# Attention-head pipeline beside the input projections: steps from the probability transpose onwards moved one chunk later on the tensor, scalar and vector engines

A Trainium2 kernel in raw Bass, reviewed for correctness before it was run.

## The reference

~~~python
import math
import jax, jax.numpy as jnp
from jax import lax
import numpy as np
D_MODEL = 2048
BATCH = 1
SEQ = 256
DEPTH = 1
N_MEM = 256
D_MIX = D_MODEL
D_CONV = 3 * D_MIX // 8
D_POOL = 3 * D_MIX // 8
D_XATT = D_MIX // 4
CONV_HEAD_DIM = 128
CONV_HEADS = D_CONV // CONV_HEAD_DIM
CONV_WIDTH = 3
POOL_WINDOWS = (2, 4, 8, 16)
POOL_GROUPS = len(POOL_WINDOWS)
POOL_GROUP_DIM = D_POOL // POOL_GROUPS
XATT_HEADS = 4
XATT_HEAD_DIM = D_XATT // XATT_HEADS
D_FF = ((8 * D_MODEL // 3 + 255) // 256) * 256
FFN_CONV_WIDTH = 3
D_IN = 3 * D_CONV + D_POOL + D_XATT
EPS = 1e-6
def rmsnorm(x, g):
    xf = x.astype(jnp.float32)
    y = xf * lax.rsqrt(jnp.mean(xf * xf, axis=-1, keepdims=True) + EPS)
    return (y * g.astype(jnp.float32)).astype(x.dtype)
def causal_dwconv(u, w):
    k = w.shape[0]
    s = u.shape[1]
    up = jnp.pad(u, ((0, 0), (k - 1, 0), (0, 0)))
    out = w[k - 1] * u
    for j in range(k - 1):
        out = out + w[j] * up[:, j:j + s]
    return out
def causal_pool_minus_self(v):
    s = v.shape[1]
    vf = v.astype(jnp.float32)
    c = jnp.pad(jnp.cumsum(vf, axis=1), ((0, 0), (1, 0), (0, 0), (0, 0)))
    t = jnp.arange(s, dtype=jnp.float32)[None, :, None]
    outs = []
    for g, k in enumerate(POOL_WINDOWS):
        cg = c[:, :, g]
        hi = cg[:, 1:]
        lo = jnp.pad(cg[:, :s + 1 - k], ((0, 0), (k - 1, 0), (0, 0)))
        cnt = jnp.minimum(t + 1.0, float(k))
        outs.append((hi - lo) / cnt - vf[:, :, g])
    return jnp.stack(outs, axis=2).astype(v.dtype)
def first_inputs(seed: int = 0) -> dict:
    key = jax.random.key(seed)
    ks = jax.random.split(key, 18)
    f32 = jnp.float32
    nrm = lambda k, shape, scale: (jax.random.normal(k, shape, f32) * scale)
    gain = lambda k, shape: 1.0 + 0.05 * jax.random.normal(k, shape, f32)
    L = DEPTH
    return {
        "x": jax.random.normal(ks[0], (BATCH, SEQ, D_MODEL), f32),
        "mem": jax.random.normal(ks[1], (BATCH, N_MEM, D_MODEL), f32),
        "g_mix": gain(ks[2], (L, D_MODEL)),
        "g_mem": gain(ks[3], (L, D_MODEL)),
        "w_in": nrm(ks[4], (L, D_MODEL, D_IN), D_MODEL ** -0.5),
        "conv_w": nrm(ks[5], (L, CONV_WIDTH, D_CONV), CONV_WIDTH ** -0.5),
        "pool_w": nrm(ks[6], (L, POOL_GROUPS, POOL_GROUP_DIM, POOL_GROUP_DIM), POOL_GROUP_DIM ** -0.5),
        "pool_scale": gain(ks[7], (L, D_POOL)),
        "w_kv": nrm(ks[8], (L, D_MODEL, 2 * D_XATT), D_MODEL ** -0.5),
        "w_out": nrm(ks[9], (L, D_MIX, D_MODEL), D_MIX ** -0.5),
        "g_ffn": gain(ks[10], (L, D_MODEL)),
        "w_up": nrm(ks[11], (L, D_MODEL, 2 * D_FF), D_MODEL ** -0.5),
        "ffn_conv_w": nrm(ks[12], (L, FFN_CONV_WIDTH, 2 * D_FF), FFN_CONV_WIDTH ** -0.5),
        "ffn_conv_b": nrm(ks[13], (L, 2 * D_FF), 0.01),
        "w_down": nrm(ks[14], (L, D_FF, D_MODEL), D_FF ** -0.5),
        "g_final": gain(ks[15], (D_MODEL,)),
    }
def first_block(x, mem, g_mix, g_mem, w_in, conv_w, pool_w, pool_scale, w_kv, w_out,
              g_ffn, w_up, ffn_conv_w, ffn_conv_b, w_down, g_final):
    b, s, _ = x.shape
    split_pts = [D_CONV, 2 * D_CONV, 3 * D_CONV, 3 * D_CONV + D_POOL]
    att_scale = 1.0 / math.sqrt(XATT_HEAD_DIM)
    for l in range(DEPTH):
        h = rmsnorm(x, g_mix[l])
        z = h @ w_in[l]
        cb, cc, cx, pv, q = jnp.split(z, split_pts, axis=-1)
        conv_out = cb * causal_dwconv(cc * cx, conv_w[l])
        pooled = causal_pool_minus_self(pv.reshape(b, s, POOL_GROUPS, POOL_GROUP_DIM))
        pool_out = jnp.einsum('bsgc,gcd->bsgd', pooled, pool_w[l]).reshape(b, s, D_POOL)
        pool_out = pool_out * pool_scale[l]
        m = rmsnorm(mem, g_mem[l])
        kv = m @ w_kv[l]
        k, v = jnp.split(kv, 2, axis=-1)
        k = k.reshape(b, N_MEM, XATT_HEADS, XATT_HEAD_DIM)
        v = v.reshape(b, N_MEM, XATT_HEADS, XATT_HEAD_DIM)
        qh = q.reshape(b, s, XATT_HEADS, XATT_HEAD_DIM)
        scores = jnp.einsum('bshd,bmhd->bhsm', qh, k).astype(jnp.float32) * att_scale
        probs = jax.nn.softmax(scores, axis=-1).astype(x.dtype)
        att = jnp.einsum('bhsm,bmhd->bshd', probs, v).reshape(b, s, D_XATT)
        mix = jnp.concatenate([conv_out, pool_out, att], axis=-1)
        x = x + mix @ w_out[l]
        h = rmsnorm(x, g_ffn[l])
        u = causal_dwconv(h @ w_up[l], ffn_conv_w[l]) + ffn_conv_b[l]
        gate, val = jnp.split(u, 2, axis=-1)
        x = x + (jax.nn.silu(gate) * val) @ w_down[l]
    return rmsnorm(x, g_final)
HEAD_DIM = 128
MIX_WIDTH = D_MODEL
A_HEADS = MIX_WIDTH // (2 * HEAD_DIM)
B_HEADS = MIX_WIDTH // (2 * HEAD_DIM)
A_WIDTH = A_HEADS * HEAD_DIM
B_WIDTH = B_HEADS * HEAD_DIM
DIFF_DIM = HEAD_DIM // 2
IN_WIDTH = 3 * A_WIDTH + 3 * B_WIDTH
DILATED_CONFIGS = ((128, 1), (512, 4), (2048, 16))
ROPE_THETA = 500000.0
ROPE_FRACTION = 4
D_FF_2 = ((-(-8 * D_MODEL // 3) + 255) // 256) * 256
Q_BLOCK = 128
RMS_EPS = 1e-6
SUBLN_EPS = 1e-5
NEG_INF = -1e30
def rmsnorm_2(x, g, eps=RMS_EPS):
    xf = x.astype(jnp.float32)
    y = xf * lax.rsqrt(jnp.mean(xf * xf, axis=-1, keepdims=True) + eps)
    return (y * g.astype(jnp.float32)).astype(x.dtype)
def rope_tables(seq, rot_dim):
    inv_freq = ROPE_THETA ** (-jnp.arange(0, rot_dim, 2, dtype=jnp.float32) / rot_dim)
    ang = jnp.arange(seq, dtype=jnp.float32)[:, None] * inv_freq[None, :]
    return jnp.cos(ang), jnp.sin(ang)
def rope(x, cos, sin):
    r2 = cos.shape[-1]
    shape = (x.shape[1],) + (1,) * (x.ndim - 3) + (r2,)
    c, s = cos.reshape(shape), sin.reshape(shape)
    x1, x2 = x[..., :r2], x[..., r2:2 * r2]
    return jnp.concatenate([x1 * c - x2 * s, x2 * c + x1 * s, x[..., 2 * r2:]], axis=-1).astype(x.dtype)
def dilated_branch(q, k, v, dil, half):
    B, S, H, Dh = q.shape
    L = S // dil
    nb = -(-L // half)
    Lp = nb * half
    def by_residue(a):
        return a.reshape(B, L, dil, H, Dh).transpose(0, 2, 3, 1, 4)
    qs = jnp.pad(by_residue(q), ((0, 0), (0, 0), (0, 0), (0, Lp - L), (0, 0))).reshape(B, dil, H, nb, half, Dh)
    kpad = ((0, 0), (0, 0), (0, 0), (half, Lp - L + half), (0, 0))
    kp = jnp.pad(by_residue(k), kpad).reshape(B, dil, H, nb + 2, half, Dh)
    vp = jnp.pad(by_residue(v), kpad).reshape(B, dil, H, nb + 2, half, Dh)
    def band(a):
        return jnp.concatenate([a[:, :, :, :-2], a[:, :, :, 1:-1], a[:, :, :, 2:]], axis=4)
    kb, vb = band(kp), band(vp)
    s = jnp.einsum('brhnqe,brhnke->brhnqk', qs, kb, preferred_element_type=jnp.float32) * (Dh ** -0.5)
    blk = jnp.arange(nb)[:, None, None]
    qa = jnp.arange(half)[None, :, None]
    kj = jnp.arange(3 * half)[None, None, :]
    kpos = blk * half - half + kj
    dist = kj - half - qa
    mask = (jnp.abs(dist) <= half) & (kpos >= 0) & (kpos < L)
    s = jnp.where(mask, s, NEG_INF)
    m = jnp.max(s, axis=-1, keepdims=True)
    p = jnp.exp(s - m)
    den = jnp.sum(p, axis=-1)
    o = jnp.einsum('brhnqk,brhnke->brhnqe', p, vb.astype(jnp.float32)) / den[..., None]
    lse = m[..., 0] + jnp.log(den)
    o = o.reshape(B, dil, H, Lp, Dh)[:, :, :, :L].transpose(0, 3, 1, 2, 4).reshape(B, S, H, Dh)
    lse = lse.reshape(B, dil, H, Lp)[:, :, :, :L].transpose(0, 3, 1, 2).reshape(B, S, H)
    return o, lse
def dilated_attention(q, k, v):
    outs, lses = [], []
    for window, dil in DILATED_CONFIGS:
        o, lse = dilated_branch(q, k, v, dil, window // (2 * dil))
        outs.append(o)
        lses.append(lse)
    w = jax.nn.softmax(jnp.stack(lses, axis=0), axis=0)
    return jnp.einsum('gbsh,gbshe->bshe', w, jnp.stack(outs, axis=0))
def diff_attention(q, k, v, lam):
    B, S, H, _, d = q.shape
    nqb = S // Q_BLOCK
    qb = q.reshape(B, nqb, Q_BLOCK, H, 2, d).transpose(1, 0, 3, 4, 2, 5)
    kt = k.transpose(0, 2, 3, 1, 4)
    vt = v.transpose(0, 2, 1, 3)
    def one_block(qblk):
        s = jnp.einsum('bhcqe,bhcke->bhcqk', qblk, kt, preferred_element_type=jnp.float32) * (d ** -0.5)
        p = jax.nn.softmax(s, axis=-1)
        a = p[:, :, 0] - lam * p[:, :, 1]
        return jnp.einsum('bhqk,bhke->bhqe', a, vt.astype(jnp.float32))
    o = lax.map(one_block, qb)
    return o.transpose(1, 0, 3, 2, 4).reshape(B, S, H, 2 * d)
def second_inputs(seed: int = 0) -> dict:
    key = jax.random.key(seed)
    ks = jax.random.split(key, 11)
    f32 = jnp.float32
    def dense(k, shape):
        return jax.random.normal(k, shape, f32) * (shape[-2] ** -0.5)
    def gain(k, shape):
        return 1.0 + 0.02 * jax.random.normal(k, shape, f32)
    return {
        'x': jax.random.normal(ks[0], (BATCH, SEQ, D_MODEL), f32),
        'norm_attn': gain(ks[1], (DEPTH, D_MODEL)),
        'w_in': dense(ks[2], (DEPTH, D_MODEL, IN_WIDTH)),
        'lambda_qk': 0.1 * jax.random.normal(ks[3], (DEPTH, 4, DIFF_DIM), f32),
        'subln': gain(ks[4], (DEPTH, 2 * DIFF_DIM)),
        'w_out': dense(ks[5], (DEPTH, MIX_WIDTH, D_MODEL)),
        'norm_ffn': gain(ks[6], (DEPTH, D_MODEL)),
        'w_gate': dense(ks[7], (DEPTH, D_MODEL, D_FF_2)),
        'w_up': dense(ks[8], (DEPTH, D_MODEL, D_FF_2)),
        'w_down': dense(ks[9], (DEPTH, D_FF_2, D_MODEL)),
        'norm_final': gain(ks[10], (D_MODEL,)),
    }
def second_block(x, norm_attn, w_in, lambda_qk, subln, w_out, norm_ffn, w_gate, w_up, w_down, norm_final):
    B, S, _ = x.shape
    cos_a, sin_a = rope_tables(S, HEAD_DIM // ROPE_FRACTION)
    cos_b, sin_b = rope_tables(S, DIFF_DIM // ROPE_FRACTION)
    splits = [A_WIDTH, 2 * A_WIDTH, 3 * A_WIDTH, 3 * A_WIDTH + B_WIDTH, 3 * A_WIDTH + 2 * B_WIDTH]
    for l in range(DEPTH):
        h = rmsnorm_2(x, norm_attn[l])
        proj = h @ w_in[l]
        qa, ka, va, qb, kb, vb = jnp.split(proj, splits, axis=-1)
        qa = rope(qa.reshape(B, S, A_HEADS, HEAD_DIM), cos_a, sin_a)
        ka = rope(ka.reshape(B, S, A_HEADS, HEAD_DIM), cos_a, sin_a)
        va = va.reshape(B, S, A_HEADS, HEAD_DIM)
        ya = dilated_attention(qa, ka, va).astype(x.dtype).reshape(B, S, A_WIDTH)
        lam_init = 0.8 - 0.6 * math.exp(-0.3 * l)
        lq = lambda_qk[l].astype(jnp.float32)
        lam = jnp.exp(jnp.sum(lq[0] * lq[1])) - jnp.exp(jnp.sum(lq[2] * lq[3])) + lam_init
        qb = rope(qb.reshape(B, S, B_HEADS, 2, DIFF_DIM), cos_b, sin_b)
        kb = rope(kb.reshape(B, S, B_HEADS, 2, DIFF_DIM), cos_b, sin_b)
        vb = vb.reshape(B, S, B_HEADS, 2 * DIFF_DIM)
        yb = diff_attention(qb, kb, vb, lam)
        yb = (rmsnorm_2(yb, subln[l], SUBLN_EPS) * (1.0 - lam_init)).astype(x.dtype).reshape(B, S, B_WIDTH)
        x = x + jnp.concatenate([ya, yb], axis=-1) @ w_out[l]
        h = rmsnorm_2(x, norm_ffn[l])
        x = x + (jax.nn.silu(h @ w_gate[l]) * (h @ w_up[l])) @ w_down[l]
    return rmsnorm_2(x, norm_final)
def setup_inputs(seed=0):
    out = dict(first_inputs(seed))
    for name, value in second_inputs(seed + 1).items():
        if name != "x":
            out[name + "_2"] = value
    return out
def reference(
    x, mem, g_mix, g_mem, w_in, conv_w, pool_w, pool_scale, w_kv, w_out, g_ffn, w_up,
    ffn_conv_w, ffn_conv_b, w_down, g_final, norm_attn_2, w_in_2, lambda_qk_2, subln_2, w_out_2,
    norm_ffn_2, w_gate_2, w_up_2, w_down_2, norm_final_2,
):
    x = first_block(
        x, mem, g_mix, g_mem, w_in, conv_w, pool_w, pool_scale, w_kv, w_out, g_ffn, w_up,
        ffn_conv_w, ffn_conv_b, w_down, g_final,
    )
    return second_block(
        x, norm_attn_2, w_in_2, lambda_qk_2, subln_2, w_out_2, norm_ffn_2, w_gate_2, w_up_2,
        w_down_2, norm_final_2,
    )
_drawn_inputs = setup_inputs
def setup_inputs(seed=0):
    import zlib
    import numpy as np
    out = dict(_drawn_inputs(seed))
    spreads = {}
    factors = {'g_mem': 8.0,
     'ffn_conv_b': 5.265,
     'norm_attn_2': 2.68,
     'subln_2': 5.867,
     'norm_ffn_2': 4.275,
     'norm_final_2': 2.761}
    for name, (base, spread) in spreads.items():
        noise = np.random.default_rng([zlib.crc32(name.encode()), seed]).standard_normal(out[name].shape)
        drawn = base * np.exp(spread * noise) if base else spread * noise
        out[name] = __import__('jax').numpy.asarray(drawn.astype(out[name].dtype))
    for name, factor in factors.items():
        out[name] = (out[name] * factor).astype(out[name].dtype)
    return out
~~~

## The kernel before

This version passed the check below.

Parts that the change does not touch are left out, as marked.

~~~python
import math
from contextlib import ExitStack
import numpy as np
import concourse.bass as bass
from concourse import mybir
F32, F32R = mybir.dt.float32, mybir.dt.float32r
ACT, ALU, AX = mybir.ActivationFunctionType, mybir.AluOpType, mybir.AxisListType
P = 128
S = 256
D = 2048
KT = D // P
FF = 5632
FT = FF // P
N_HEADS_X = 4
N_HEADS_A = 8
N_HEADS_B = 8
RING = 4
CHUNK_K = 4
PAIR = 2 * P
LOOKAHEAD = 3
WINDOWS = (2, 4, 8, 16)
GROUP = 192
PAD = max(WINDOWS)
ROT_A, ROT_B = 32, 16
LAM_INIT = 0.8 - 0.6 * math.exp(-0.3 * 0)
EPS, SUBLN_EPS = 1e-6, 1e-5
Z_CB, Z_CC, Z_CX, Z_PV, Z_Q, Z_K, Z_V = 0, 6, 12, 18, 24, 28, 32
Z_INVCNT, Z_POOLW = 36, 40
POOL_BLOCKS = [(h, a, b) for h in range(2) for b in range(3) for a in range(3) if abs(a - b) < 2]
POOL_PARTS = [[(0, 128, 0)], [(0, 64, 0), (64, 128, 1)], [(0, 128, 1)],
# ... lines 31 to 56 left out
HEADS_AT = {2: [(0, "v")], 3: [(0, "q")], 4: [(0, "k")], 5: [(0, "w"), (1, "v")], 6: [(1, "q")], 7: [(1, "k")], 8: [(1, "w")]}
POOL_AT = {4: 0, 5: 1, 6: 2, 7: 3, 9: 4, 10: 5}
CONV_AT = {8: 0, 11: 1, 13: 2}
POOL_MM_AT = 12
# ... lines 61 to 101 left out
def build(nc, xT, memT, w_kv, w_in, w_out, w_up, w_down, w_in_2, w_out_2, w_up_2, w_gate_2, w_down_2,
          gains, conv_w, pool_w, pool_scale, ffn_conv_w, ffn_conv_b, lambda_qk, subln,
          ident_c, logc_c, ropea_c, ropeb_c, invcnt_c, outT):
    PH = phases()
    by_name = {ph.name: ph for ph in PH}
    ctx = ExitStack()
    with ctx:
        def sem(name):
            return ctx.enter_context(nc.semaphore(name))
        def sb(name, shape, dt=F32):
            return ctx.enter_context(nc.sbuf_tensor(name, shape, dt))
# ... lines 113 to 148 left out
        with ExitStack() as mixer:
            z = mixer.enter_context(nc.sbuf_tensor("z", [P, 48, S], F32))
            mixs = mixer.enter_context(nc.sbuf_tensor("mixs", [P, KT, 2, S], F32R))
            sc = mixer.enter_context(nc.sbuf_tensor("sc", [P, 2, 2, 2, S], F32))
        acts = sb("acts", [P, FT, 2, S], F32R)
        proj = ctx.enter_context(nc.psum_tensor("proj", [P, 4, 512], F32))
        misc = ctx.enter_context(nc.psum_tensor("misc", [P, 4, 512], F32))
# ... lines 156 to 181 left out
        N_BLOCK, N_FINAL = 3, 6
# ... lines 183 to 196 left out
        POOLW_LOADS = 16 * (1 + sum(max(a * P, g * GROUP) < min((a + 1) * P, (g + 1) * GROUP) and
# ... lines 198 to 204 left out
        NORMS = len(norms) + 1
# ... lines 206 to 239 left out
        def _(sp):
# ... lines 241 to 251 left out
            for ph in PH:
                if ph.name == "kv":
# ... lines 254 to 260 left out
                    for i in range(1, ph.pairs // 2):
                        load_pair(ph, i, 0)
                        load_pair(ph, i, 1)
                elif ph.name == "in1":
                    for n in range(ph.pairs):
                        load_pair(ph, n // 2, n % 2, n)
                elif ph.name == "in2":
                    with sp.Fori(1, ph.pairs // 6 + 1) as turn:
                        for m in range(6):
# ... lines 270 to 279 left out
        def _(pe):
            def project_pair(ph, i, a, first=False, at=None):
                q, mv = 2 * i + a, moving[ph.name]
                for c in range(ph.chunks):
# ... lines 284 to 291 left out
                    if first and ph.name == "out1":
                        pe.wait_ge(mixs_ready, 8 + 5 + c // 3)
                        pe.wait_ge(heads_done, N_HEADS_X)
                    elif first and ph.name == "out2":
                        pe.wait_ge(heads_done, N_HEADS_X + N_HEADS_A + N_HEADS_B - (2 if c < 3 else 0))
                    elif first:
                        ready, before, each = inputs[ph.name]
                        pe.wait_ge(ready, before + each * (c + 1))
# ... lines 300 to 305 left out
                            hi, lo = w_hi[:, s, kk, P * j:P * j + P], w_lo[:, s, kk, P * j:P * j + P]
                            nc.tensor.matmul(out, hi, mv[:, k, 0, :], start=(c == 0 and kk == 0), stop=False)
                            nc.tensor.matmul(out, hi, mv[:, k, 1, :], start=False, stop=False)
                            last = nc.tensor.matmul(out, lo, mv[:, k, 0, :], start=False, stop=(c == ph.chunks - 1 and kk == CHUNK_K - 1))
                    last.then_inc(chunk_used, 1)
            def token_sums(n, sums, sums_g=None):
                pe.wait_ge(ssum_ready, n)
                for out, s in ((stat, sums), (stat_g, sums_g)):
                    if s is not None:
                        nc.tensor.matmul(out, ones[:], s[:, 0, :], start=True, stop=False)
                        last = nc.tensor.matmul(out, ones[:], s[:, 1, :], start=False, stop=True)
                last.then_inc(stat_done, 1)
            def pool_products():
                pe.wait_ge(poolw_loaded, POOLW_LOADS)
                for t in range(6):
                    h, b = divmod(t, 3)
                    blocks = [(n, a) for n, (hh, a, bb) in enumerate(POOL_BLOCKS) if (hh, bb) == (h, b)]
                    pe.wait_ge(pooled_ready, 6)
                    out = misc[:, t // 2, S * (t % 2):S * (t % 2) + S]
                    for m, (n, a) in enumerate(blocks):
                        last = nc.tensor.matmul(out, poolw[:, n, :], z[:, Z_PV + 3 * h + a, :], start=(m == 0), stop=(m == len(blocks) - 1))
                    if t % 2:
                        last.then_inc(pool_mm_done, 1)
            def score(hd, h):
                n = hd.number(h)
                if hd.kind == "X":
                    pe.wait_ge(bank_free, by_name["in1"].pair0 + hd.t + 1)
                else:
                    pe.wait_ge(roped, 2 * (hd.t - 1))
                if not (isinstance(n, int) and n == 0):
                    pe.wait_ge(scores_read, n)
                rows = P // hd.comps
                for c in range(hd.comps):
                    for t in range(2):
                        last = nc.tensor.matmul(scores[:, c, t, :], z[rows * c:rows * c + rows, hd.zq + h, P * t:P * t + P],
                                                z[rows * c:rows * c + rows, hd.zk + h, :], start=True, stop=True)
                last.then_inc(scored, 1)
            def turn_v(hd):
                if hd.kind != "X":
                    pe.wait_ge(bank_free, by_name["in2"].pair0 + 3 * (hd.t - 1))
                if not (isinstance(hd.t, int) and hd.t == 0):
                    pe.wait_ge(probs_copied, 2 * hd.t)
                for h in range(2):
                    for m in range(2):
                        last = nc.tensor.transpose(v_ps[:, h, m, :], z[:, hd.zv + h, P * m:P * m + P], ident[:])
                last.then_inc(v_turned, 1)
            def turn_probs(hd, h):
                n = hd.number(h)
                pe.wait_ge(probs_ready, n + 1)
                if h == 0:
                    pe.wait_ge(v_copied, hd.t + 1)
                else:
                    pe.wait_ge(probs_copied, n)
                for m in range(2):
                    for t in range(2):
                        last = nc.tensor.transpose(probs_t[:, m, P * t:P * t + P], sc[:, h, 0, t, P * m:P * m + P], ident[:])
                last.then_inc(probs_turned, 1)
            def weigh(hd, h):
                n = hd.number(h)
                pe.wait_ge(probs_copied, n + 1)
                if h == 1 and hd.kind == "B":
                    pe.wait_ge(att_root_ready, hd.sub + 1)
                elif not (isinstance(n, int) and n == 0):
                    pe.wait_ge(heads_done, n)
                for m in range(2):
                    last = nc.tensor.matmul(o_ps, v_sb[:, h, m, :], pT[:, m, :], start=(m == 0), stop=(m == 1))
                last.then_inc(attended, 1)
            def head_sums(hd, h):
                pe.wait_ge(att_sq_ready, hd.sub + h + 1)
                nc.tensor.matmul(head_stat, ones[:], ysq, start=True, stop=True).then_inc(att_stat_done, 1)
            def heads_step(hd, part, c):
                if (part, c) == ("v", 3):
                    score(hd, 0)
                if (part, c) == ("q", 1):
                    score(hd, 1)
                if (part, c) == ("q", 2):
                    turn_v(hd)
                if (part, c) == ("k", 0):
                    turn_probs(hd, 0)
                if (part, c) == ("k", 2):
                    weigh(hd, 0)
                    turn_probs(hd, 1)
                if hd.kind == "B":
                    if (part, c) == ("w", 0):
                        head_sums(hd, 0)
                    if (part, c) == ("w", 2):
                        weigh(hd, 1)
                    if (part, c) == ("x", 0):
                        head_sums(hd, 1)
                elif (part, c) == ("w", 1):
                    weigh(hd, 1)
            def last_heads_step(c):
                a, b = heads_a(3), heads_b(3)
                if c == 0:
                    head_sums(b, 1)
                    score(a, 1)
                    turn_v(a)
                if c == 1:
                    turn_probs(a, 0)
                if c == 2:
                    weigh(a, 0)
                    turn_probs(a, 1)
                if c == 3:
                    weigh(a, 1)
            pe.wait_ge(consts_ready, 1)
            for ph in PH:
                place = {"in1": 0, "in2": (0, 0), "out2": "tail"}.get(ph.name)
                project_pair(ph, 0, 0, first=True, at=place)
                if ph.name in norms:
                    token_sums(norms.index(ph.name) + 1, a_gate if ph.name == "kv" else ssum,
                               ssum_g if ph.name == "in2" else None)
                if ph.name == "in1":
                    pe.wait_ge(tables_loaded, 16 * (len(tables) - 1))
                    for n in range(1, ph.pairs):
                        project_pair(ph, n // 2, n % 2, at=n)
                elif ph.name == "in2":
                    for m in range(1, 6):
                        project_pair(ph, m // 2, m % 2, at=(m, 0))
                    with pe.Fori(1, ph.pairs // 6) as g:
                        for m in range(6):
                            project_pair(ph, 3 * g + m // 2, m % 2, at=(m, g))
                else:
                    project_pair(ph, 0, 1)
                    with pe.Fori(1, ph.pairs // 2) as i:
                        project_pair(ph, i, 0)
                        project_pair(ph, i, 1)
            token_sums(NORMS, ssum)
        @block.scalar
        def _(act):
            def split_hi(ph, i, a, c):
                if (at := ahead(ph, 2 * i + a, c)) is None:
                    return
                q, c = at
                s = c % RING
                act.wait_ge(raw_loaded[s], 16 * (ph.slot0[s] + q * ph.slot_uses[s] + c // RING + 1))
                wait_slot(act, ph, q, c, chunk_used)
                nc.scalar.activation(w_hi[:, s, :, :], raw[:, s, :, :], ACT.Copy).then_inc(hi_ready, 1)
            def norm_input(src, tile, dst, row):
                nc.scalar.activation(sq[:], src, ACT.Square)
                for j in range(2):
                    last = nc.scalar.activation(dst[:, bass.ds(tile + j, 1), 0, :], src[:, j:j + 1, :], ACT.Copy,
                                                scale=gain[:, row, bass.ds(tile + j, 1)])
                last.then_inc(res_hi_ready, 1)
            def prepare(n, src, loaded, dst, row, sq_free):
                act.wait_ge(loaded[n // 2], 16)
                if sq_free is not None:
                    act.wait_ge(*sq_free)
                norm_input(src[:, 2 * n:2 * n + 2, :], 2 * n, dst, row)
            def root(n):
                act.wait_ge(stat_done, n)
                nc.scalar.activation(rt[:], stat, ACT.Sqrt, bias=eps[:, 0:1], scale=1.0 / D).then_inc(root_ready, 1)
            def leave(stage, ph, i, a, at=None):
                q = 2 * i + a
                if stage == 0 and q_is(i, a, 0) and ph.name in norms:
                    root(norms.index(ph.name) + 1)
                    if ph.name == "in2":
                        act.wait_ge(mean_g_ready, 1)
                        nc.scalar.activation(rt[:], sq_g[:, 0, :], ACT.Sqrt, bias=eps[:, 0:1], scale=1.0 / D).then_inc(root_ready, 1)
                if stage == 0 and ph.kind in ("res", "res2", "last"):
                    act.wait_ge(bank_free, ph.pair0 + q + 1)
                    if ph.kind == "res2":
                        for j in range(2):
                            nc.scalar.activation(sq_g[:, j:j + 1, :], x[:, bass.ds(2 * q + j, 1), :], ACT.Square,
                                                 scale=gain[:, N_BLOCK, bass.ds(2 * q + j, 1)])
                    if ph.kind != "last":
                        norm_input(x[:, bass.ds(2 * q, 2), :], 2 * q, xs, gain_row[ph.name])
                    else:
                        nc.scalar.activation(sq[:], x[:, bass.ds(2 * q, 2), :], ACT.Square).then_inc(res_hi_ready, 1)
                if ph.kind == "ffn" and stage == 0:
                    act.wait_ge(bank_free, ph.pair0 + q + 1)
                    dst = (a_gate, a_val)[a]
                    for j in range(2):
                        t = a * FT + 2 * i + j
                        last = nc.scalar.activation(dst[:, j, :], u[:, j, 2:2 + S], ACT.Identity,
                                                    bias=fcb[:, bass.ds(t, 1)], scale=fcw[:, 2, bass.ds(t, 1)])
                    last.then_inc(tap2_ready, 1)
                if ph.kind in ("ffn", "glu") and a == 0 and stage == 2:
                    if ph.kind == "ffn":
                        act.wait_ge(taps_ready, q + 2)
                    else:
                        act.wait_ge(bank_free, ph.pair0 + q + 1)
                    nc.scalar.activation(silu[:], a_gate[:], ACT.Silu).then_inc(silu_ready, 1)
                if ph.kind in ("ffn", "glu") and a == 1 and stage == 3:
                    act.wait_ge(prod_ready, ph.glu0 + i + 1)
                    nc.scalar.activation(acts[:, bass.ds(2 * i, 2), 0, :], a_val[:], ACT.Copy).then_inc(act_hi_ready, 1)
            def conv_tap(t):
                act.wait_ge(conv_g_ready, t + 1)
                for j in range(2):
                    last = nc.scalar.activation(silu[:, j, :], u[:, j, 2:2 + S], ACT.Copy, scale=cw[:, 2, 2 * t + j:2 * t + j + 1])
                last.then_inc(conv_tap_ready, 1)
            def conv_hi(t):
                act.wait_ge(conv_p_ready, t + 1)
                nc.scalar.activation(mixs[:, Z_CB + 2 * t:Z_CB + 2 * t + 2, 0, :], silu[:], ACT.Copy).then_inc(conv_hi_ready, 1)
            def pool_out():
                for m in range(3):
                    act.wait_ge(pool_mm_done, m + 1)
                    for j in range(2):
                        t = 2 * m + j
                        last = nc.scalar.activation(mixs[:, 6 + t, 0, :], misc[:, m, S * j:S * j + S], ACT.Copy, scale=pscale[:, t:t + 1])
                    last.then_inc(pool_hi_ready, 1)
            def copy_v(hd):
                act.wait_ge(v_turned, hd.t + 1)
                if not (isinstance(hd.t, int) and hd.t == 0):
                    act.wait_ge(attended, 2 * hd.t)
                nc.scalar.activation(v_sb[:], v_ps, ACT.Copy).then_inc(v_copied, 1)
            def exps(hd, h):
                act.wait_ge(max_ready, hd.number(h) + 1)
                for c in range(hd.comps):
                    for t in range(2):
                        m = 2 * c + t
                        last = nc.scalar.activation(sc[:, h, c, t, :], sc[:, h, c, t, :], ACT.Exp, bias=neg_max[:, h, m:m + 1],
                                                    scale=1.0, accum_out=den[:, h, m:m + 1])
                last.then_inc(exp_ready, 1)
            def copy_probs(hd, h):
                n = hd.number(h)
                act.wait_ge(probs_turned, n + 1)
                if not (isinstance(n, int) and n == 0):
                    act.wait_ge(attended, n)
                nc.scalar.activation(pT[:], probs_t, ACT.Copy).then_inc(probs_copied, 1)
            def head_out(hd, h):
                n = hd.number(h)
                act.wait_ge(attended, n + 1)
                if hd.kind != "B":
                    nc.scalar.activation(mixs[:, bass.ds(hd.mix + h, 1), 0, :], o_ps.unsqueeze(1), ACT.Copy).then_inc(att_hi_ready, 1)
                    return
                act.wait_ge(heads_done, n)
                nc.scalar.activation(y_sb, o_ps, ACT.Copy)
                nc.scalar.activation(ysq, o_ps, ACT.Square).then_inc(att_sq_ready, 1)
            def head_root(hd, h):
                act.wait_ge(att_stat_done, hd.sub + h + 1)
                nc.scalar.activation(rt[:], head_stat, ACT.Sqrt, bias=eps[:, 1:2], scale=1.0 / P).then_inc(att_root_ready, 1)
            def head_hi(hd, h):
                act.wait_ge(att_y_ready, hd.sub + h + 1)
                nc.scalar.activation(mixs[:, bass.ds(hd.mix + h, 1), 0, :], y_sb.unsqueeze(1), ACT.Copy).then_inc(att_hi_ready, 1)
            def heads_step(hd, part, c):
                if (part, c) == ("q", 1):
                    exps(hd, 0)
                if (part, c) == ("q", 3):
                    copy_v(hd)
                if (part, c) == ("k", 0):
                    exps(hd, 1)
                if (part, c) == ("k", 1):
                    copy_probs(hd, 0)
                if (part, c) == ("k", 3):
                    head_out(hd, 0)
                    copy_probs(hd, 1)
                if hd.kind == "B":
                    if (part, c) == ("w", 1):
                        head_root(hd, 0)
                    if (part, c) == ("w", 2):
                        head_hi(hd, 0)
                    if (part, c) == ("w", 3):
                        head_out(hd, 1)
                    if (part, c) == ("x", 1):
                        head_root(hd, 1)
                    if (part, c) == ("x", 2):
                        head_hi(hd, 1)
                elif (part, c) == ("w", 2):
                    head_out(hd, 1)
            def last_heads_step(c):
                a, b = heads_a(3), heads_b(3)
                if c == 0:
                    exps(a, 0)
                    head_root(b, 1)
                    copy_v(a)
                if c == 1:
                    exps(a, 1)
                    head_hi(b, 1)
                    copy_probs(a, 0)
                if c == 2:
                    head_out(a, 0)
                    copy_probs(a, 1)
                if c == 3:
                    head_out(a, 1)
            kv = by_name["kv"]
            act.wait_ge(gain_loaded, 16)
            act.wait_ge(consts_ready, 1)
            for c in range(-LOOKAHEAD, 0):
                split_hi(kv, 0, 0, c)
                for n in (2 * (c + LOOKAHEAD), 2 * (c + LOOKAHEAD) + 1):
                    prepare(n, z, mem_loaded, mixs, gain_row["mem"], (mixs_ready, n) if n else None)
            for n in (6, 7):
                prepare(n, z, mem_loaded, mixs, gain_row["mem"], (mixs_ready, n))
            def slot(ph, i, a, before, at=None):
                for c in range(ph.chunks):
                    if before is not None and c < 4:
                        leave(c, *before)
                    if ph.name == "kv" and c in (1, 2):
                        n = 2 * (2 * i + a) + c - 1
                        prepare(n, x, x_loaded, xs, gain_row["x"], (xs_ready, n) if n else (mixs_ready, 8))
                    if ph.name == "in1":
                        if c == 1 and at in CONV_AT:
                            conv_tap(CONV_AT[at])
                        if c == 3 and at in CONV_AT and at != ph.pairs - 1:
                            conv_hi(CONV_AT[at])
                        if c == 1 and at == POOL_MM_AT:
                            pool_out()
                    if ph.name == "out1" and at == "end of conv" and c == 0:
                        conv_hi(2)
                    if ph.name == "in2" and isinstance(at[1], int) and at == (0, 0) and c == 2:
                        act.wait_ge(lam_ready, 1)
                        nc.scalar.activation(lam_sum[:], lam_sum[:], ACT.Exp).then_inc(lam_exp_ready, 1)
                    for hd, part in heads_beside(None if at == "end of conv" else at):
                        heads_step(hd, part, c)
                    if at == "tail":
                        last_heads_step(c)
                    split_hi(ph, i, a, c)
            before = None
            for ph in PH:
                last_i = ph.pairs // 2 - 1
                if ph.name == "in1":
                    for n in range(ph.pairs):
                        if n == 2:
                            act.wait_ge(tables_loaded, 16 * (len(tables) - 1))
                        slot(ph, n // 2, n % 2, before, n)
                        before = (ph, n // 2, n % 2, n)
                    continue
                if ph.name == "in2":
                    for m in range(6):
                        slot(ph, m // 2, m % 2, before, (m, 0))
                        before = (ph, m // 2, m % 2, (m, 0))
                    with act.Fori(1, ph.pairs // 6) as g:
                        for m in range(6):
                            i = 3 * g + m // 2
                            slot(ph, i, m % 2, (ph, 3 * g + (m - 1) // 2, (m - 1) % 2, ((m - 1) % 6, g)), (m, g))
                    before = (ph, last_i, 1, (5, ph.pairs // 6 - 1))
                    continue
                slot(ph, 0, 0, before, {"out1": "end of conv", "out2": "tail"}.get(ph.name))
                if ph.name == "kv":
                    for i in range(last_i):
                        slot(ph, i, 1, (ph, i, 0))
                        slot(ph, i + 1, 0, (ph, i, 1))
                else:
                    slot(ph, 0, 1, (ph, 0, 0))
                    slot(ph, 1, 0, (ph, 0, 1))
# ... lines 641 to 648 left out
        def _(dve):
# ... lines 650 to 695 left out
            def leave(stage, ph, i, a, at=None):
                q = 2 * i + a
                banks = proj[:, 2 * a:2 * a + 2, 0:S]
                if stage == 0:
                    if q_is(i, a, 0) and ph.name == "in2":
                        norm_of_norm()
                    elif q_is(i, a, 0) and ph.name in norms:
                        reciprocal_root(root_number(ph), r_mem if ph.name == "kv" else r[:])
                    dve.wait_ge(chunk_used, chunk_index(ph, q + 1, 0))
# ... lines 705 to 757 left out
                                        ALU.subtract).then_inc(mixs_ready, 1)
            def pool_tile(t):
                v = z[:, Z_PV + t, :]
                step(nc.vector.tensor_copy(levels[:, 0, PAD:], v))
                for w in range(max(p[2] for p in POOL_PARTS[t]) + 1):
                    src = levels[:, w % 2, :]
                    step(nc.vector.tensor_tensor(levels[:, (w + 1) % 2, PAD:], src[:, PAD:], src[:, PAD - 2 ** w:PAD + S - 2 ** w], ALU.add))
                for p0, p1, w in POOL_PARTS[t]:
                    last = nc.vector.tensor_tensor(levels[p0:p1, (w + 1) % 2, PAD:], levels[p0:p1, (w + 1) % 2, PAD:], invcnt[p0:p1, w, :], ALU.mult)
                step(last)
                for p0, p1, w in POOL_PARTS[t]:
                    last = nc.vector.tensor_tensor(z[p0:p1, Z_PV + t, :], levels[p0:p1, (w + 1) % 2, PAD:], z[p0:p1, Z_PV + t, :], ALU.subtract)
                last.then_inc(pooled_ready, 1)
                dve.wait_ge(pooled_ready, t + 1)
            def pool_out():
                for m in range(3):
                    dve.wait_ge(pool_hi_ready, m + 1)
                    for j in range(2):
                        t = 2 * m + j
                        last = nc.vector.scalar_tensor_tensor(mixs[:, 6 + t, 1, :], misc[:, m, S * j:S * j + S], pscale[:, t:t + 1],
                                                              mixs[:, 6 + t, 0, :].bitcast(F32), ALU.mult, ALU.subtract)
                    last.then_inc(mixs_ready, 1)
            def rope(hd, tiles, n):
                rows, table, half = (P, ropeb, ROT_B // 2) if hd.kind == "B" else (ROT_A, ropea, ROT_A // 2)
                zt, kept, turned = z[0:rows, tiles:tiles + 2, :], sq_g[0:rows], sq[0:rows]
                nc.vector.tensor_tensor(kept, zt, over(table[:, 0, :], 2, rows), ALU.mult)
                step(nc.vector.stream_shuffle(turned, zt, [k + half if k < half else k - half if k < 2 * half else k for k in range(32)]))
                step(nc.vector.tensor_tensor(turned, turned, over(table[:, 1, :], 2, rows), ALU.mult))
                nc.vector.tensor_tensor(zt, kept, turned, ALU.add).then_inc(roped, 1)
                dve.wait_ge(roped, 2 * (hd.t - 2) + n + 1)
            def maxima(hd, h):
                n, scale = hd.number(h), (P // hd.comps) ** -0.5
                dve.wait_ge(scored, n + 1)
                if not (isinstance(n, int) and n < 2):
                    dve.wait_ge(probs_turned, n - 1)
                for c in range(hd.comps):
                    if hd.kind == "A":
                        last = nc.vector.scalar_tensor_tensor(sc[:, h, c], scores[:, c], scale, logc[:], ALU.mult, ALU.add)
                    else:
                        last = nc.vector.tensor_scalar(sc[:, h, c], scores[:, c], scale, None, ALU.mult)
                last.then_inc(scores_read, 1)
                dve.wait_ge(scores_read, n + 1)
                for c in range(hd.comps):
                    last = nc.vector.reduce_max(neg_max[:, h, 2 * c:2 * c + 2], sc[:, h, c], AX.X, negate=True)
                last.then_inc(max_ready, 1)
            def normalise(hd, h):
                dve.wait_ge(exp_ready, hd.number(h) + 1)
                step(nc.vector.reciprocal(rden[:, h, 0:2 * hd.comps], den[:, h, 0:2 * hd.comps]))
                if hd.comps == 2:
                    step(nc.vector.tensor_scalar(rden[:, h, 2:4], rden[:, h, 2:4], neg_lam[:, 0:1], None, ALU.mult))
                for t in range(2):
                    last = nc.vector.tensor_scalar(sc[:, h, 0, t, :], sc[:, h, 0, t, :], rden[:, h, t:t + 1], None, ALU.mult)
                if hd.comps == 2:
                    step(last)
                    for t in range(2):
                        last = nc.vector.scalar_tensor_tensor(sc[:, h, 0, t, :], sc[:, h, 1, t, :], rden[:, h, 2 + t:3 + t], sc[:, h, 0, t, :],
                                                              ALU.mult, ALU.add)
                last.then_inc(probs_ready, 1)
            def head_norm(hd, h):
                dve.wait_ge(att_root_ready, hd.sub + h + 1)
                step(nc.vector.reciprocal(r_sub[:], rt[:]))
                nc.vector.scalar_tensor_tensor(y_sb, y_sb, sg[:, 0:1], r_sub[:], ALU.mult, ALU.mult).then_inc(att_y_ready, 1)
            def head_lo(hd, h):
                n, src = hd.number(h), y_sb if hd.kind == "B" else o_ps
                dve.wait_ge(att_hi_ready, n + 1)
                mix = bass.ds(hd.mix + h, 1)
                nc.vector.tensor_tensor(mixs[:, mix, 1, :], src.unsqueeze(1), mixs[:, mix, 0, :].bitcast(F32), ALU.subtract).then_inc(heads_done, 1)
            def heads_step(hd, part, c):
                if (part, c) == ("q", 0):
                    maxima(hd, 0)
                if (part, c) == ("q", 2):
                    maxima(hd, 1)
                if (part, c) == ("q", 3):
                    normalise(hd, 0)
                if (part, c) == ("k", 1):
                    normalise(hd, 1)
                if hd.kind == "B":
                    if (part, c) == ("w", 1):
                        head_norm(hd, 0)
                    if (part, c) == ("w", 2):
                        head_lo(hd, 0)
                    if (part, c) == ("x", 1):
                        head_norm(hd, 1)
                    if (part, c) == ("x", 2):
                        head_lo(hd, 1)
                elif (part, c) in (("k", 3), ("w", 2)):
                    head_lo(hd, 0 if part == "k" else 1)
            def last_heads_step(c):
                a, b = heads_a(3), heads_b(3)
                if c == 0:
                    maxima(a, 0)
                    head_norm(b, 1)
                    maxima(a, 1)
                if c == 1:
                    normalise(a, 0)
                    head_lo(b, 1)
                    normalise(a, 1)
                if c == 2:
                    head_lo(a, 0)
                if c == 3:
                    head_lo(a, 1)
            def take_lambda():
                dve.wait_ge(lam_loaded, 16)
                step(nc.vector.tensor_tensor(lam[:, 0:4:2, :], lam[:, 0:4:2, :], lam[:, 1:4:2, :], ALU.mult))
                nc.vector.tensor_reduce(lam_sum[:], lam[:, 0:4:2, :], AX.X, ALU.add).then_inc(lam_ready, 1)
                step(nc.vector.tensor_scalar(sg[:], sg[:], 1.0 - LAM_INIT, None, ALU.mult))
                dve.wait_ge(lam_exp_ready, 1)
                step(nc.vector.tensor_tensor(neg_lam[:], lam_sum[:, 1:2], lam_sum[:, 0:1], ALU.subtract))
                step(nc.vector.tensor_scalar(neg_lam[:], neg_lam[:], -LAM_INIT, None, ALU.add))
            nc.vector.memset(ones[:], 1.0)
            nc.vector.memset(eps[:, 0:1], EPS)
            nc.vector.memset(eps[:, 1:2], SUBLN_EPS)
            nc.vector.memset(u[:, :, 0:2], 0.0).then_inc(taps_ready, 1)
            step(nc.vector.memset(ssum[:], 0.0))
            nc.vector.memset(a_gate[:], 0.0).then_inc(consts_ready, 1)
            dve.wait_ge(consts_ready, 1)
            dve.wait_ge(gain_loaded, 16)
            step(nc.vector.tensor_tensor(gain[:, 7, :], gain[:, N_BLOCK, :], gain[:, 4, :], ALU.mult))
            kv = by_name["kv"]
            def prepare_mem(n):
                norm_input_lo(n, z[:, 2 * n:2 * n + 2, :], 2 * n, mixs, gain_row["mem"], a_gate, mixs_ready, n == KT // 2 - 1)
            for c in range(-LOOKAHEAD, 0):
                split_lo(kv, 0, 0, c)
                for n in (2 * (c + LOOKAHEAD), 2 * (c + LOOKAHEAD) + 1):
                    prepare_mem(n)
            for n in (6, 7):
                prepare_mem(n)
            def slot(ph, i, a, before, at=None):
                for c in range(ph.chunks):
                    if before is not None and c < 4:
                        leave(c, *before)
                    if ph.name == "kv" and c in (1, 2):
                        n = 2 * (2 * i + a) + c - 1
                        norm_input_lo(KT // 2 + n, x[:, 2 * n:2 * n + 2, :], 2 * n, xs, gain_row["x"], ssum, xs_ready, n == KT // 2 - 1)
                    if ph.name == "in1":
                        in1_step(at, c)
                    if ph.name == "in2":
                        in2_step(*at, c)
                    if at == "end of conv" and c == 0:
                        dve.wait_ge(bank_free, ph.pair0)
                        conv_gate(2)
                        conv_lo(2)
                    for hd, part in heads_beside(None if at == "end of conv" else at):
                        heads_step(hd, part, c)
                    if at == "tail":
                        last_heads_step(c)
                    split_lo(ph, i, a, c)
            def in1_step(n, c):
                if n in CONV_AT:
                    t, ends = CONV_AT[n], n == by_name["in1"].pairs - 1
                    if c == 1:
                        dve.wait_ge(bank_free, by_name["in1"].pair0 + n)
                        conv_g(t)
                    if c == 2:
                        conv_taps(t)
                        if not ends:
                            conv_gate(t)
                    if c == 3 and not ends:
                        conv_lo(t)
                if n in POOL_AT and c == 3:
                    pool_tile(POOL_AT[n])
                if n == POOL_MM_AT and c == 3:
                    pool_out()
            def in2_step(m, g, c):
# ... lines 922 to 1001 left out
def kernel(**inputs):
# ... lines 1003 to 1022 left out
    args = {n: nc.dram_tensor("in_" + n, v.shape, mybir.dt.from_np(v.dtype), kind="ExternalInput").ap() for n, v in given.items()}
    args["outT"] = nc.dram_tensor("outT", (D, S), F32, kind="ExternalOutput").ap()
# ... lines 1025 to 1028 left out
~~~

## The change

The attention heads run in the gaps of the weight-streaming projections, one small step per chunk. The change gives the cross-engine hand-overs into `turn_probs` more slack. From `turn_probs(hd, 0)` onwards, the transposes, weighted sums, evacuations and sub-layer norms each move one chunk later, so that the tensor engine finds its operands ready instead of stalling. Steps that ran in chunk 3 of a slot move into chunk 0 of the next part, so for B heads `head_out(hd, 1)` goes from `("w", 3)` to `("x", 0)`. All semaphores and wait values stay as they were.

~~~diff
--- before.py
+++ after.py
@@ -379,21 +379,21 @@
                 if (part, c) == ("q", 1):
                     score(hd, 1)
                 if (part, c) == ("q", 2):
                     turn_v(hd)
-                if (part, c) == ("k", 0):
+                if (part, c) == ("k", 1):
                     turn_probs(hd, 0)
-                if (part, c) == ("k", 2):
+                if (part, c) == ("k", 3):
                     weigh(hd, 0)
                     turn_probs(hd, 1)
                 if hd.kind == "B":
-                    if (part, c) == ("w", 0):
+                    if (part, c) == ("w", 1):
                         head_sums(hd, 0)
-                    if (part, c) == ("w", 2):
+                    if (part, c) == ("w", 3):
                         weigh(hd, 1)
-                    if (part, c) == ("x", 0):
+                    if (part, c) == ("x", 1):
                         head_sums(hd, 1)
-                elif (part, c) == ("w", 1):
+                elif (part, c) == ("w", 2):
                     weigh(hd, 1)
             def last_heads_step(c):
                 a, b = heads_a(3), heads_b(3)
                 if c == 0:
@@ -543,25 +543,25 @@
                 if (part, c) == ("q", 3):
                     copy_v(hd)
                 if (part, c) == ("k", 0):
                     exps(hd, 1)
-                if (part, c) == ("k", 1):
+                if (part, c) == ("k", 2):
                     copy_probs(hd, 0)
-                if (part, c) == ("k", 3):
+                if (part, c) == ("w", 0):
                     head_out(hd, 0)
                     copy_probs(hd, 1)
                 if hd.kind == "B":
-                    if (part, c) == ("w", 1):
+                    if (part, c) == ("w", 2):
                         head_root(hd, 0)
-                    if (part, c) == ("w", 2):
+                    if (part, c) == ("w", 3):
                         head_hi(hd, 0)
-                    if (part, c) == ("w", 3):
+                    if (part, c) == ("x", 0):
                         head_out(hd, 1)
-                    if (part, c) == ("x", 1):
+                    if (part, c) == ("x", 2):
                         head_root(hd, 1)
-                    if (part, c) == ("x", 2):
+                    if (part, c) == ("x", 3):
                         head_hi(hd, 1)
-                elif (part, c) == ("w", 2):
+                elif (part, c) == ("w", 3):
                     head_out(hd, 1)
             def last_heads_step(c):
                 a, b = heads_a(3), heads_b(3)
                 if c == 0:
@@ -831,18 +831,18 @@
                     normalise(hd, 0)
                 if (part, c) == ("k", 1):
                     normalise(hd, 1)
                 if hd.kind == "B":
-                    if (part, c) == ("w", 1):
+                    if (part, c) == ("w", 2):
                         head_norm(hd, 0)
-                    if (part, c) == ("w", 2):
+                    if (part, c) == ("w", 3):
                         head_lo(hd, 0)
-                    if (part, c) == ("x", 1):
+                    if (part, c) == ("x", 2):
                         head_norm(hd, 1)
-                    if (part, c) == ("x", 2):
+                    if (part, c) == ("x", 3):
                         head_lo(hd, 1)
-                elif (part, c) in (("k", 3), ("w", 2)):
-                    head_lo(hd, 0 if part == "k" else 1)
+                elif (part, c) in (("w", 0), ("w", 3)):
+                    head_lo(hd, 0 if c == 0 else 1)
             def last_heads_step(c):
                 a, b = heads_a(3), heads_b(3)
                 if c == 0:
                     maxima(a, 0)
~~~

## The check

The check is the build for the chip, then a run in the instruction-level simulator with its race detector on. The run must end, and the outputs must be finite and agree with the reference within bounds. The ways it can end:

A. it passes
B. a data race: two accesses to the same memory (SBUF, PSUM or DRAM) that nothing orders, a PSUM bank conflict among them
C. a semaphore race: a wait that different increments can meet, or an increment or clear that is not ordered with a wait and can change what the wait sees
D. deadlock or hang: instructions wait on each other for ever, whether the build finds the cycle, the simulator stops, or the run times out
E. NaN or inf turns up in an output or on the way
F. wrong values: finite, but they differ from the reference by more than the check allows
G. a read of memory that was never written or still holds another tile's data, or an access out of bounds
H. the build refuses the kernel: no space, an operand or instruction that the hardware rules do not allow, or a check of the builder such as low-precision accumulation
I. the chip stops the program with an error

## The review, before the run

All head hand-overs are guarded by counting semaphores with absolute targets. Moving a step cannot therefore break the order the waits give, provided every step is still issued once per head, the increments of each semaphore keep their order, no engine's program order closes a cycle and the waits still order each moved step against every other use of its buffers and banks.

**Regular chain, B head.**
- PE k1 `turn_probs(0)` needs DVE q3 and ACT q3. ACT k2 copies. PE k3 runs `weigh(0)` and `turn_probs(1)`, and DVE k1 has already normalised head 1.
- ACT w0 runs `head_out(0)` and `copy_probs(1)`. PE w1 sums, ACT w2 takes the root and DVE w2 norms. ACT w3 runs `head_hi` and DVE w3 `head_lo`.
- PE w3 `weigh(1)` needs only the w2 root and the w0 copy. ACT x0 `head_out(1)` needs PE w3 and DVE w3. Then come PE x1, ACT x2, DVE x2, ACT x3, DVE x3.
- Each step waits on the same or an earlier chunk. With LOOKAHEAD 3 and RING 4 no cycle appears.

**X and A heads.** PE w2, ACT w3 and DVE w3 follow in order. `head_lo(hd, 0 if c == 0 else 1)` matches `("w", 0)` and `("w", 3)`. X head 1 ends in slot 8, before the pool products use `misc` in slot 12. Safe.

**Buffers.**
- `pT`: `copy_probs` waits `attended` n. Safe.
- `probs_t` and `v_ps`: `turn_v` waits `probs_copied` 2t, and `turn_probs` waits `v_copied` or `probs_copied`. Safe.
- `v_sb`: `copy_v` waits `attended` 2t. Safe.
- `sc`: `maxima` waits `probs_turned` n-1. Safe.
- `o_ps`: `weigh` waits `heads_done` n, or for B head 1 `att_root_ready`, which follows both reads of `o_ps`. This also keeps the engines apart on the bank, as the Trainium skill's page "PSUM — Partial Sum Buffer" demands.
- `y_sb`: `head_out` waits `heads_done` n. Safe.
- The storage behind `y_sb` and `ysq` is not shown, so an alias with `sq` or `sq_g`, which `rope` uses, cannot be excluded. Small risk.

**Shapes, dtypes and numerics.** None of these is touched.

**Least trusted: the end of the pipeline.** The last B pair, `heads_b(3)`, has no "x" part through `heads_step`. Its x work is written by hand in `last_heads_step`, run beside the first out2 slot (`at == "tail"`):
- PE c0 has `head_sums(b, 1)`.
- ACT has `head_root(b, 1)` at c0 and `head_hi(b, 1)` at c1.
- DVE has `head_norm(b, 1)` at c0 and `head_lo(b, 1)` at c1.

These are exactly the old x0, x1 and x2 steps. `heads_beside("tail")` is not shown. It cannot also yield (b(3), "x"), because the earlier version would then have scaled `y_sb` twice and counted `heads_done` twice.

The change moves `head_out(hd, 1)` across the part boundary from `("w", 3)` to `("x", 0)`. ACT's `last_heads_step` did not receive a `head_out(b, 1)`. Its c0 is still `exps(a, 0)`, `head_root(b, 1)`, `copy_v(a)`. So `head_out(b(3), 1)` is issued nowhere.

**Counts for `att_sq_ready`.** There are eight B heads. Head 0 of four pairs gives 4, from ACT w0. Head 1 of pairs 0 to 2 gives 3, from x0 in slots (0, 1) to (0, 3). The total is 7. PE's tail `head_sums(b, 1)` waits `hd.sub + h + 1`, which is 6 + 1 + 1 = 8 if `sub` counts the earlier B heads.

PE stops there. ACT stops in `head_root(b, 1)` on `att_stat_done`. DVE stops in `head_norm(b, 1)` on `att_root_ready`. `heads_done` stays at 17, while out2's first chunks ask for 20 - 2 = 18. The ring then stops draining, so the loads stop too.

This is the unsatisfiable wait that the Trainium skill's page "Debugging Trainium Hangs" lists first among kernel-level causes. No wrong value reaches an output, because execution never passes the start of out2.

The other boundary moves stay inside slots that exist for every pair. `head_out(hd, 0)` and `copy_probs(hd, 1)` go from k3 to w0, and b(3) has its w part in the last in2 slot. For `heads_a(3)` the tail carries its own complete list, unchanged.

Chances: A 2%, B 2%, C 1%, D 92%, E 0.5%, F 1%, G 1%, H 0.4%, I 0.1%.

Forecast: D.

## The result

The version deadlocked.

~~~text
DeadlockException: Deadlock detected!
simulate(): machine quiescent with 12 timeline(s) still parked — deadlock:
  core 0 I-10434: parked on SemWait { wait: SyncWait { sync_type: semaphore, id: 159, ant_name: Some("att_stat_done"), wait_mode: sem_ge_imm, wait_value: Some(8), wait_reg: None }, receive_overhead_ns: 8 }
  core 0 I-10436: parked on DeviceAcquire { device: Engine { engine: Activation, component: WAIT_STAGE }, role: OTHER, parts: DeviceParts { mask: 65535, mode: 0 } }
  core 0 I-13162: parked on SemWait { wait: SyncWait { sync_type: semaphore, id: 160, ant_name: Some("att_root_ready"), wait_mode: sem_ge_imm, wait_value: Some(8), wait_reg: None }, receive_overhead_ns: 7 }
  core 0 I-13164: parked on DeviceAcquire { device: Engine { engine: DVE, component: WAIT_STAGE }, role: OTHER, parts: DeviceParts { mask: 65535, mode: 0 } }
  core 0 I-13166: parked on DeviceAcquire { device: Engine { engine: DVE, component: WAIT_STAGE }, role: OTHER, parts: DeviceParts { mask: 65535, mode: 0 } }
  core 0 I-13881: parked on SemWait { wait: SyncWait { sync_type: semaphore, id: 96, ant_name: Some("barrier_Pool_Activation_PE_DVE_SP_gather"), wait_mode: sem_ge_imm, wait_value: Some(4), wait_reg: None }, receive_overhead_ns: 8 }
  core 0 I-13965: parked on SemWait { wait: SyncWait { sync_type: semaphore, id: 116, ant_name: Some("lo_ready"), wait_mode: sem_ge_reg, wait_value: None, wait_reg: Some("SP_tmp_849") }, receive_overhead_ns: 0 }
  core 0 I-6599: parked on DeviceAcquire { device: Engine { engine: PE, component: WAIT_STAGE }, role: OTHER, parts: DeviceParts { mask: 65535, mode: 0 } }
  core 0 I-6599: parked on SemWait { wait: SyncWait { sync_type: semaphore, id: 158, ant_name: Some("att_sq_ready"), wait_mode: sem_ge_imm, wait_value: Some(8), wait_reg: None }, receive_overhead_ns: 29 }
  core 0 I-6601: parked on DeviceAcquire { device: Engine { engine: PE, component: WAIT_STAGE }, role: OTHER, parts: DeviceParts { mask: 65535, mode: 0 } }
  The program has branches, so an instruction said to be still to come may never run.
  Core 0: PE is stuck at I-6599 (Matmult, kernel.py:375): att_sq_ready (Sem158) is 7 and must be >= 8. Everything found on this core that adds to it has run; ACT I-10380 (Activation, kernel.py:533) is the last in program order.
  Core 0: SP is stuck at I-13965 (FusedRegOps, just before kernel.py:249): lo_ready (Sem116) is 467 and must be >= 468. DVE I-13171 (TensorTensor, kernel.py:662) would add 1, but comes 5 instructions after I-13162, where DVE is stuck; 110 more instructions would add to it.
[cut]
~~~

## The repair

A later version passed the same check. Against the failing version:

~~~diff
--- before.py
+++ after.py
@@ -391,21 +391,21 @@
                     if (part, c) == ("w", 3):
                         weigh(hd, 1)
                     if (part, c) == ("x", 1):
                         head_sums(hd, 1)
                 elif (part, c) == ("w", 2):
                     weigh(hd, 1)
             def last_heads_step(c):
                 a, b = heads_a(3), heads_b(3)
                 if c == 0:
+                    turn_v(a)
+                    score(a, 1)
                     head_sums(b, 1)
-                    score(a, 1)
-                    turn_v(a)
                 if c == 1:
                     turn_probs(a, 0)
                 if c == 2:
                     weigh(a, 0)
                     turn_probs(a, 1)
                 if c == 3:
                     weigh(a, 1)
             pe.wait_ge(consts_ready, 1)
             for ph in PH:
@@ -559,21 +559,22 @@
                     if (part, c) == ("x", 2):
                         head_root(hd, 1)
                     if (part, c) == ("x", 3):
                         head_hi(hd, 1)
                 elif (part, c) == ("w", 3):
                     head_out(hd, 1)
             def last_heads_step(c):
                 a, b = heads_a(3), heads_b(3)
                 if c == 0:
+                    head_out(b, 1)
                     exps(a, 0)
+                    copy_v(a)
                     head_root(b, 1)
-                    copy_v(a)
                 if c == 1:
                     exps(a, 1)
                     head_hi(b, 1)
                     copy_probs(a, 0)
                 if c == 2:
                     head_out(a, 0)
                     copy_probs(a, 1)
                 if c == 3:
                     head_out(a, 1)
@@ -840,20 +841,20 @@
                         head_norm(hd, 1)
                     if (part, c) == ("x", 3):
                         head_lo(hd, 1)
                 elif (part, c) in (("w", 0), ("w", 3)):
                     head_lo(hd, 0 if c == 0 else 1)
             def last_heads_step(c):
                 a, b = heads_a(3), heads_b(3)
                 if c == 0:
                     maxima(a, 0)
+                    maxima(a, 1)
                     head_norm(b, 1)
-                    maxima(a, 1)
                 if c == 1:
                     normalise(a, 0)
                     head_lo(b, 1)
                     normalise(a, 1)
                 if c == 2:
                     head_lo(a, 0)
                 if c == 3:
                     head_lo(a, 1)
             def take_lambda():
~~~

## Which parts matter

Each of these was run through the same check:

- only the part of the repair at lines 400 to 402 (from `head_sums(b, 1)`) of the failing version: deadlocked, as before
- only the part of the repair at lines 568 to 570 (from `exps(a, 0)`) of the failing version: passed the check
- only the part of the repair at lines 849 to 850 (from `head_norm(b, 1)`) of the failing version: deadlocked, as before

## Why

The fault is a step lost at a part boundary. In ACT's `heads_step` the change moved `head_out(hd, 1)` for B heads from `("w", 3)` to `("x", 0)`. The last B pair does not get its "x" part from `heads_step`; `last_heads_step`, beside the first out2 slot, issues that work by hand. The change left this function alone. Its ACT chunk 0 is still `exps(a, 0)`, `head_root(b, 1)`, `copy_v(a)`, with `b = heads_b(3)`. No instruction therefore evacuates head 1 of the last B pair.

Every B head must pass `nc.scalar.activation(ysq, o_ps, ACT.Square).then_inc(att_sq_ready, 1)` once. Four head 0s and three head 1s give 7. In the tail PE runs `head_sums(b, 1)` first, and its wait is `pe.wait_ge(att_sq_ready, hd.sub + h + 1)`, which is 6 + 1 + 1 = 8. The tool reports "att_sq_ready (Sem158) is 7 and must be >= 8" at kernel.py:375. Counted back from the hunk headers, that is the matmul in `head_sums`. It also says that everything found that adds to the semaphore has run, the last in program order being at kernel.py:533, which is the `ysq` line.

In code order:
- PE is at the first head step of its tail chunk 0. No holder lies ahead on any engine; the increment does not exist.
- ACT has passed `exps(a, 0)` and stands in `head_root(b, 1)`, on "att_stat_done" >= 8, which PE's stuck matmul would add.
- DVE has passed `maxima(a, 0)` and stands in `head_norm(b, 1)`, on "att_root_ready" >= 8, which ACT's stuck step would add.
- SP waits for "lo_ready" 468 at 467; the next increment is five instructions behind the stuck DVE instruction.

So this is a chain that ends in a missing increment, not a cycle.

The runs of parts decide the repair. The ACT part alone passed; the PE part alone and the DVE part alone deadlocked as before. The ACT part holds two edits: `head_out(b, 1)` is added in front of `exps(a, 0)`, and `copy_v(a)` moves before `head_root(b, 1)`. Only the first can raise `att_sq_ready`, so it is the cure. The step then exists for all eight B heads, with its own waits on `attended` and `heads_done`, and no check is silenced.

The `copy_v(a)` move, the new order on PE and the swap of `maxima(a, 1)` with `head_norm(b, 1)` on DVE add no increment. They change the order of the steps in the tail, and so where the engines wait. Adding `head_out(b, 1)` without the `copy_v(a)` move should pass by the code: PE's `head_sums(b, 1)` then needs only that step, and `turn_v(a)` follows on PE. That is not run.

The evidence does not settle whether the moves onto later chunks saved any time. It also does not show `heads_beside`, so that the "x" parts of the three earlier pairs are issued is inferred from the count of 7, which does not say in which slots.

## On a chip

By the code it would hang a chip too: PE waits for an eighth increment that no instruction makes, whatever the timing. The Trainium skill's page "Debugging Trainium Hangs" names unsatisfiable semaphore waits as a cause of kernel hangs, which end in the runtime's timeout. No run on a chip is shown.

## The review in hindsight

The review forecast D and named the cause. The deciding step was to compare the hand-written tail with the moved steps: "ACT's `last_heads_step` did not receive a `head_out(b, 1)`." It then counted 4 + 3 = 7 against 6 + 1 + 1 = 8, and the tool printed those two numbers. The three stops it predicted on PE, ACT and DVE are all in the report.

One detail was looser than the rest. It placed the "x" parts of the earlier pairs "in slots (0, 1) to (0, 3)" as a fact, although `heads_beside` is left out above; the total of 7 holds without it. This does not affect the forecast. It also said that the loads stop because "The ring then stops draining"; the tool shows SP held by `lo_ready`, which the stuck DVE has not raised, and that agrees.

## What to carry to other kernels

When a pipeline step moves across a slot or part boundary, look for every place where the last trip is drained by hand and check that the step appears there too. Count each semaphore's increments over all trips and the tail against the largest wait. Absolute wait values do not supply a step that is issued nowhere; here 7 increments met a wait for 8.
